# A change to a kernel

A Trainium2 kernel in Tile. Each change is traced through the code before it is run; then its result is given, and at the end why.

## The inputs

From the reference program:

~~~python
D_MODEL = 1024
BATCH = 1
SEQ = 256
DEPTH = 1
HEAD_DIM = 64
BLOCK = 128
DIL_PATTERNS = ((128, 1), (512, 4), (2048, 16))
N_DIL_GROUPS = 3
DIL_HEADS_PER_GROUP = 8
DIL_HEADS = N_DIL_GROUPS * DIL_HEADS_PER_GROUP
DIL_WIDTH = DIL_HEADS * HEAD_DIM
DIL_MERGED = DIL_HEADS_PER_GROUP * HEAD_DIM
SWA_WINDOW = 128
SWA_Q_HEADS = 16
SWA_KV_HEADS = 2
SWA_Q_WIDTH = SWA_Q_HEADS * HEAD_DIM
SWA_KV_WIDTH = SWA_KV_HEADS * HEAD_DIM
IN_WIDTHS = (DIL_WIDTH, DIL_WIDTH, DIL_WIDTH, SWA_Q_WIDTH, SWA_KV_WIDTH, SWA_KV_WIDTH, D_MODEL, D_MODEL)
IN_WIDTH = sum(IN_WIDTHS)
MOE_GROUPS = 4
EXPERTS_PER_GROUP = 8
N_EXPERTS = MOE_GROUPS * EXPERTS_PER_GROUP
TOP_K = 2
D_EXPERT = 512
RMS_EPS = 1e-6
kernel_name = 'hybrid_dilated_swa_sink_hiermoe_block'
_drawn_inputs = setup_inputs
def setup_inputs(seed: int = 0) -> dict:
    key = jax.random.key(seed)
    ks = jax.random.split(key, 20)
    f32 = jnp.float32
    def nrm(k, shape, fan_in):
        return jax.random.normal(k, shape, f32) * (fan_in ** -0.5)
    return {
        'x': jax.random.normal(ks[0], (BATCH, SEQ, D_MODEL), f32),
        'g_mix': 1.0 + 0.05 * jax.random.normal(ks[1], (DEPTH, D_MODEL), f32),
        'w_in': nrm(ks[2], (DEPTH, D_MODEL, IN_WIDTH), D_MODEL),
        'sinks': jax.random.normal(ks[3], (DEPTH, SWA_Q_HEADS), f32),
        'w_br_dil': nrm(ks[4], (DEPTH, DIL_MERGED, D_MODEL), DIL_MERGED),
        'w_br_swa': nrm(ks[5], (DEPTH, SWA_Q_WIDTH, D_MODEL), SWA_Q_WIDTH),
        'w_out': nrm(ks[6], (DEPTH, D_MODEL, D_MODEL), D_MODEL),
        'g_ffn': 1.0 + 0.05 * jax.random.normal(ks[7], (DEPTH, D_MODEL), f32),
        'w_group': nrm(ks[8], (DEPTH, D_MODEL, MOE_GROUPS), D_MODEL),
        'b_group': 0.01 * jax.random.normal(ks[9], (DEPTH, MOE_GROUPS), f32),
        'w_router': nrm(ks[10], (DEPTH, D_MODEL, N_EXPERTS), D_MODEL),
        'b_router': 0.01 * jax.random.normal(ks[11], (DEPTH, N_EXPERTS), f32),
        'w_e_gate': nrm(ks[12], (DEPTH, N_EXPERTS, D_MODEL, D_EXPERT), D_MODEL),
        'w_e_up': nrm(ks[13], (DEPTH, N_EXPERTS, D_MODEL, D_EXPERT), D_MODEL),
        'w_e_down': nrm(ks[14], (DEPTH, N_EXPERTS, D_EXPERT, D_MODEL), D_EXPERT),
        'g_final': 1.0 + 0.05 * jax.random.normal(ks[15], (D_MODEL,), f32),
    }
def setup_inputs(seed=0):
    import zlib
    import numpy as np
    out = dict(_drawn_inputs(seed))
    spreads = {}
    factors = {'b_group': 6.28, 'b_router': 3.94}
    for name, (base, spread) in spreads.items():
        noise = np.random.default_rng([zlib.crc32(name.encode()), seed]).standard_normal(out[name].shape)
        drawn = base * np.exp(spread * noise) if base else spread * noise
        out[name] = __import__('jax').numpy.asarray(drawn.astype(out[name].dtype))
    for name, factor in factors.items():
        out[name] = (out[name] * factor).astype(out[name].dtype)
    return out
~~~

## The kernel

This version passes the check below.

~~~python
from contextlib import ExitStack
import numpy as np
import concourse.bass as bass
import concourse.tile as tile
from concourse import mybir
from concourse._compat import with_exitstack
F32 = mybir.dt.float32
F32R = mybir.dt.float32r
I32 = mybir.dt.int32
U32 = mybir.dt.uint32
AF = mybir.ActivationFunctionType
ALU = mybir.AluOpType
AX = mybir.AxisListType
P = 128
T = 256
D = 1024
NT = T // P
NK = D // P
EPS = 1e-6
NE = 32
NG = 4
HID = 512
CAP = 32
REP = P // CAP
DIL_UNITS = (1, 4, 16)
DIL_BACK = (128, 128, 128)
O_QD, O_KD, O_VD, O_QS, O_KS, O_VS, O_GD, O_GS = 0, 1536, 3072, 4608, 5632, 5760, 5888, 6912
BIG = 1e30
NSLOT = 25
WARM = 6
def _constants():
    p = np.arange(P)[:, None]
    c = np.arange(2 * P)[None, :]
    d0 = p - c[:, :P]
    d1 = p + P - c
    def dist(delta, unit, back, ratio):
        ok = (delta >= 0) & (delta % unit == 0) & (delta <= back * unit)
        return np.where(ok, delta * ratio, BIG)
    ratio = [2.0 ** (-8.0 * g / 3.0) for g in range(3)]
    cols = []
    for h in range(2):
        tok = 4 * (p % 64) + 2 * h + p // 64
        cols.append(dist(tok - (4 * (c % 64) + c // 64), DIL_UNITS[0], DIL_BACK[0], ratio[0]))
        for g in (1, 2):
            cols.append(dist(4 * (p % 64 - c[:, :64]), DIL_UNITS[g], DIL_BACK[g], ratio[g]))
    swa = [dist(d0, 1, 127, 1.0), dist(d1, 1, 127, 1.0)]
    big = np.concatenate(cols, axis=1)
    ident = np.eye(P)
    tri = (p < np.arange(P)[None, :]).astype(np.float64)
    ones = np.ones((P, P))
    count = np.tile(np.arange(1, CAP + 1)[None, :], (P, REP))
    eidx = np.tile(np.arange(NE)[None, :], (P, 1))
    gwt = np.tile(np.array([8.0, 4.0, 2.0, 1.0])[None, :], (P, 1))
    half = np.arange(P) // 64
    qd = np.stack([-0.125 / _sig_dil(2 * a + half) for a in range(4)], axis=1)
    qs = np.stack([-0.125 / _sig_swa(2 * a + half) for a in range(8)], axis=1)
    small = np.concatenate([ident, tri, ones, count, eidx, gwt, qd, qs] + swa, axis=1)
    return small.astype(np.float32), big.astype(np.float32)
def _sig_dil(i):
    return 2.0 ** (-(i + 1) / 3.0)
def _sig_swa(h):
    return 2.0 ** (-(h + 1) / 2.0)
C_ID, C_TRI, C_ONE, C_CNT, C_EIX, C_GWT, C_QD, C_QS, C_SWA = 0, 128, 256, 384, 512, 544, 548, 552, 560
C_SMALL = 944
C_BIG = 768
@with_exitstack
def tile_hybrid_block(
    ctx: ExitStack,
    tc: tile.TileContext,
    x, g_mix, w_in, sinks, w_br_dil, w_br_swa, w_out, g_ffn, w_group, b_group,
    w_router, b_router, w_e_gate, w_e_up, w_e_down, g_final, c_small, c_big, out,
):
    nc = tc.nc
    x, w_in, out = x[0], w_in[0], out[0]
    w_br_dil, w_br_swa, w_out = w_br_dil[0], w_br_swa[0], w_out[0]
    w_group, w_router = w_group[0], w_router[0]
    w_e_gate, w_e_up, w_e_down = w_e_gate[0], w_e_up[0], w_e_down[0]
    sb = ctx.enter_context(tc.tile_pool(name="sb", bufs=1))
    ps = ctx.enter_context(tc.tile_pool(name="ps", bufs=1, space=bass.MemoryType.PSUM))
    V, A, PE, SP = nc.vector, nc.scalar, nc.tensor, nc.sync
    def slot(i, shape, name, dt=F32):
        return sb.tile(shape, dt, tag=f"s{i}", name=name)
    quad = [ps.tile([P, 512], F32, tag=f"quad{g}", name=f"quad{g}") for g in range(4)]
    def bank(tag, shape, name):
        return ps.tile(shape, F32, tag=tag, name=name)
    def by_class(ap):
        return ap.rearrange("p (c j) -> p c j", c=4)
    def in_order(ap):
        return ap.rearrange("p (j c) -> p c j", c=4)
    x_rows = x.rearrange("(j c) d -> c j d", c=4)
    out_rows = out.rearrange("(j c) d -> c j d", c=4)
    def mm(o, lhsT, rhs, start, stop):
        return PE.matmul(o, lhsT, rhs, start=start, stop=stop, skip_group_check=True)
    xt = slot(0, [P, NT, D], "xt")
    cs = sb.tile([P, C_SMALL], F32, tag="cs", name="cs")
    ident = cs[:, C_ID:C_ID + P]
    grow = sb.tile([8, P], F32, tag="ct1", name="grow")
    frow = sb.tile([4, 2 * P], F32, tag="ct0", name="frow")
    SP.dma_start(xt[:, 0, :], x_rows[0:2])
    A.dma_start(ident, c_small[:, C_ID:C_ID + P])
    SP.dma_start(xt[:, 1, :], x_rows[2:4])
    A.dma_start(grow, g_mix[0].rearrange("(k p) -> k p", p=P))
    warm = sb.tile([P, 2], F32, tag="warm", name="warm")
    nc.gpsimd.memset(warm[:, 0:1], 1.0)
    nc.gpsimd.memset(warm[:, 1:2], EPS)
    eps = warm[:, 1:2]
    wout = sb.tile([P, 1], F32, tag="wout", name="wout")
    A.activation(wout, warm[:, 0:1], AF.Sqrt)
    spin = slot(24, [P, T], "spin")
    V.memset(spin[:, 0:T], 0.0)
    spun = bank("V", [P, 512], "spun")
    for _ in range(WARM):
        mm(spun[:, 0:T], spin[:, 0:P], spin[:, 0:T], True, True)
    class Stream:
        def __init__(self, items):
            self.items, self.tiles, self.n, self.free = items, {}, 0, [16, 17, 18, 19]
        def load(self):
            if self.n >= len(self.items):
                return
            src, k0, nk, c0, ncol = self.items[self.n]
            s = self.free.pop(0)
            t = slot(s, [P, 4, 512], f"w{self.n}")
            step = 2 if self.n == 0 else nk
            for j in range(0, nk, step):
                SP.dma_start(
                    t[:, j:j + step, :ncol],
                    src[(k0 + j) * P:(k0 + j + step) * P, c0:c0 + ncol].rearrange("(k p) c -> p k c", p=P),
                )
            self.tiles[self.n] = (t, s)
            self.n += 1
    units = []
    items = []
    def unit(src, nk, c0, ncol, kind, arg=None):
        first = len(items)
        for k0 in range(0, nk, 4):
            items.append((src, k0, min(4, nk - k0), c0, ncol))
        units.append(dict(first=first, nk=nk, ncol=ncol, kind=kind, arg=arg))
    for g in (1, 2, 0):
        unit(w_in, 8, O_QD + 512 * g, 512, "qd", g)
        unit(w_in, 8, O_KD + 512 * g, 512, "kd", g)
        unit(w_in, 8, O_VD + 512 * g, 512, "vd", g)
    unit(w_in, 8, O_KS, 256, "kvs")
    for j in range(2):
        unit(w_in, 8, O_QS + 512 * j, 512, "qs", j)
    for j in range(2):
        unit(w_in, 8, O_GD + 512 * j, 512, "gd", j)
    for j in range(2):
        unit(w_in, 8, O_GS + 512 * j, 512, "gs", j)
    for j in range(2):
        unit(w_br_dil, 4, 512 * j, 512, "brd", j)
    for j in range(2):
        unit(w_br_swa, 8, 512 * j, 512, "brs", j)
    for j in range(2):
        unit(w_out, 8, 512 * j, 512, "out", j)
    stream = Stream(items)
    for _ in range(4):
        stream.load()
    SP.dma_start(cs[:, P:], c_small[:, P:])
    SP.dma_start(frow, g_ffn[0].rearrange("(k c) -> k c", c=2 * P))
    cb = slot(9, [P, C_BIG], "cb")
    SP.dma_start(cb, c_big)
    sink = sb.tile([P, 16], F32, tag="sink", name="sink")
    SP.dma_start(sink, sinks[0:1, :].to_broadcast([P, 16]))
    wr = sb.tile([P, 4, 2, NG + NE], F32, tag="wr", name="wr")
    with nc.allow_non_contiguous_dma(reason="router weights: rows of 16 and 128 bytes, once"):
        for k2 in range(4):
            SP.dma_start(
                wr[:, k2, :, 0:NG], w_group[k2 * 256:(k2 + 1) * 256, :].rearrange("(p r) c -> p r c", r=2))
            SP.dma_start(
                wr[:, k2, :, NG:], w_router[k2 * 256:(k2 + 1) * 256, :].rearrange("(p r) c -> p r c", r=2))
    rb = sb.tile([P, NG + NE], F32, tag="rb", name="rb")
    SP.dma_start(rb[:, 0:NG], b_group[0:1, :].to_broadcast([P, NG]))
    SP.dma_start(rb[:, NG:], b_router[0:1, :].to_broadcast([P, NE]))
    conv_next = [0, 0]
    wtiles = {}
    wslot = {}
    def convert(order=lambda i: i):
        u, kp = conv_next
        if u >= len(units):
            return
        un = units[u]
        n, half = un["first"] + kp // 2, kp % 2
        while stream.n <= n:
            stream.load()
        raw, s = stream.tiles[n]
        nk = 2
        ncol = un["ncol"]
        w = slot(12 + convert.count % 4, [P, 2, 2, 512], f"wh{u}_{kp}", F32R)
        wslot[(u, kp)] = 12 + convert.count % 4
        convert.count += 1
        r = raw[:, 2 * half:2 * half + nk, :ncol]
        order(A.copy(w[:, 0, :, :ncol], r))
        order(V.tensor_tensor(
            out=w[:, 1, :, :ncol], in0=r, in1=w[:, 0, :, :ncol].bitcast(F32), op=ALU.subtract))
        wtiles[(u, kp)] = w
        last = kp == un["nk"] // 2 - 1
        if half == 1 or last:
            if stream.n < len(items):
                stream.free.append(s)
                stream.load()
            else:
                release(s)
        conv_next[:] = [u + 1, 0] if last else [u, kp + 1]
    convert.count = 0
    small = {}
    def sm(name, shape, dt=F32):
        return sb.tile(shape, dt, tag=name, name=name)
    def rstd_of(dst, ssq):
        A.activation(dst, ssq, AF.Sqrt, scale=1.0 / D, bias=eps)
        V.reciprocal(dst, dst)
    ht = slot(1, [P, NT, D], "ht")
    ssq = sm("ssq", [P, 2, 2])
    rs0 = sm("rs0", [P, 2])
    diag = sb.tile([P, 1024], F32, tag="PT", name="diag")
    hT_hi = slot(2, [P, NK, T], "hT_hi", F32R)
    hT_lo = slot(3, [P, NK, T], "hT_lo", F32R)
    pin = tc.keep_in_program_order
    gcol = sm("gcol", [P, 8])
    fcol = sm("fcol", [P, 4, 2])
    for t in range(NT):
        pin(A.activation(ht[:, t, 0:512], xt[:, t, 0:512], AF.Square, accum_out=ssq[:, t, 0:1]))
        pin(V.tensor_tensor_reduce(out=ht[:, t, 512:D], in0=xt[:, t, 512:D], in1=xt[:, t, 512:D], scale=1.0,
                                   scalar=0.0, op0=ALU.mult, op1=ALU.add, accum_out=ssq[:, t, 1:2]))
        if t == 1:
            gps = bank("A1", [P, 512], "gps")
            PE.transpose(gps[:, 0:8], grow, ident[0:8, 0:8])
            pin(V.tensor_copy(gcol, gps[:, 0:8]))
        pin(V.tensor_tensor(out=ssq[:, t, 0:1], in0=ssq[:, t, 0:1], in1=ssq[:, t, 1:2], op=ALU.add))
        rstd_of(rs0[:, t:t + 1], ssq[:, t, 0:1])
        pin(V.tensor_scalar(diag[:, t * P:(t + 1) * P], ident, rs0[:, t:t + 1], None, op0=ALU.mult))
    hps = [bank(b, [P, 512], f"hps{b}")[:, 0:T] for b in ("T", "V", "A0")] + [quad[k][:, 0:T] for k in range(4)]
    def turn(k):
        for t in range(NT):
            mm(hps[k][:, t * P:(t + 1) * P], xt[:, t, k * P:(k + 1) * P], diag[:, t * P:(t + 1) * P], True, True)
    for k in range(7):
        turn(k)
    for kq in range(4):
        convert(pin)
        for k in (2 * kq, 2 * kq + 1):
            pin(A.activation(hT_hi[:, k, :], hps[k], AF.Copy, scale=gcol[:, k:k + 1]))
            pin(V.scalar_tensor_tensor(
                out=hT_lo[:, k, :], in0=hps[k], scalar=gcol[:, k:k + 1],
                in1=hT_hi[:, k, :].bitcast(F32), op0=ALU.mult, op1=ALU.subtract))
            if k == 0:
                hps.append(bank("T", [P, 512], "hps7")[:, 0:T])
                turn(7)
    fps = bank("T", [P, 512], "fps")
    for r in range(2):
        PE.transpose(fps[:, 4 * r:4 + 4 * r], frow[:, r::2], ident[0:4, 0:4])
    V.tensor_copy(fcol.rearrange("p k r -> p r k"), fps[:, 0:8].rearrange("p (r k) -> p r k", r=2))
    qa = slot(4, [P, 2, 4, T], "qa", F32R)
    ka = slot(22, [P, 2, 4, T], "ka", F32R)
    kal = slot(21, [P, 4, T], "kal", F32R)
    qk = [None] + [slot(4 + g, [P, 2, 4, T], f"qk{g}") for g in (1, 2)]
    vd = [slot(7 + t, [P, 3, 512], f"v{t}") for t in range(NT)]
    kx = sb.tile([P, 2, T], F32R, tag="yh", name="kx")
    kxl = sb.tile([P, 2, T], F32R, tag="kxl", name="kxl")
    vst = sb.tile([P, 2, P], F32, tag="yl", name="vs")
    vs = [vst[:, t, :] for t in range(NT)]
    qs = [slot((10, 1)[b], [P, 8, T], f"qs{b}", F32R) for b in range(2)]
    yd = slot(11, [P, 2, 4, T], "yd", F32R)
    late = {}
    bankn = [0]
    def acc():
        bankn[0] ^= 1
        return bank(f"A{bankn[0]}", [P, 512], f"acc{acc.n}")
    acc.n = 0
    def three(o, a_hi, a_lo, b_hi, b_lo, start, stop):
        mm(o, a_hi, b_hi, start, False)
        mm(o, a_lo, b_hi, False, False)
        mm(o, a_hi, b_lo, False, stop)
    freed = []
    flip = [0]
    def copy_any(dst, src):
        flip[0] ^= 1
        if flip[0]:
            V.tensor_copy(dst, src)
        else:
            A.copy(dst, src)
    def evac(un, half, o):
        kind, arg = un["kind"], un["arg"]
        ov = o.rearrange("p (c t) -> p c t", c=2)
        if kind in ("gd", "gs"):
            c = 4 * arg + 2 * half
            copy_any(late[kind][:, c:c + 2, :], ov)
        elif kind == "kvs":
            vT = sb.tile([P, T], F32, tag="ct0", name="vT")
            for j in range(2):
                own = slice(64 * j, 64 * j + 64)
                for b in (j, 1 - j):
                    r = slice(64 * b, 64 * b + 64)
                    A.copy(in_order(kx[r, j, :]), by_class(ov[own, 0, :]))
                for b in range(2):
                    r = slice(64 * b, 64 * b + 64)
                    V.tensor_tensor(out=in_order(kxl[r, j, :]), in0=by_class(ov[own, 0, :]),
                                    in1=in_order(kx[own, j, :].bitcast(F32)), op=ALU.subtract)
            V.tensor_copy(in_order(vT), by_class(ov[:, 1, :]))
            tp = bank("T", [P, 512], "vsT")
            for t in range(NT):
                PE.transpose(tp[:, t * P:(t + 1) * P], vT[:, t * P:(t + 1) * P], ident)
            for t in range(NT):
                V.tensor_copy(vs[t], tp[:, t * P:(t + 1) * P])
        elif kind in ("qs", "qd"):
            for cc in range(2):
                c = 2 * half + cc
                src = ov[:, cc, :]
                if kind == "qd" and arg:
                    V.tensor_scalar(qk[arg][:, 0, c, :], src, cs[:, C_QD + c:C_QD + c + 1], None, op0=ALU.mult)
                    continue
                for b in range(2):
                    own, other = slice(64 * b, 64 * b + 64), slice(64 - 64 * b, 128 - 64 * b)
                    if kind == "qs":
                        j = C_QS + 4 * arg + c
                        hi, lo = (in_order(qs[b][r, 4 * arg + c, :]) for r in (own, other))
                        sv = by_class(src[own])
                    else:
                        j = C_QD + c
                        hi, lo = (qa[r, b, c, :] for r in (own, other))
                        sv = src[own]
                    A.activation(hi, sv, AF.Copy, scale=cs[own, j:j + 1])
                    V.scalar_tensor_tensor(out=lo, in0=sv, scalar=cs[own, j:j + 1], in1=hi.bitcast(F32),
                                           op0=ALU.mult, op1=ALU.subtract)
        elif kind == "kd" and arg == 0:
            c = slice(2 * half, 2 * half + 2)
            for b in range(2):
                own = slice(64 * b, 64 * b + 64)
                for r in (own, slice(64 - 64 * b, 128 - 64 * b)):
                    A.copy(ka[r, b, c, :], ov[own])
                V.tensor_tensor(out=kal[own, c, :], in0=ov[own], in1=ka[own, b, c, :].bitcast(F32), op=ALU.subtract)
        elif kind == "kd":
            A.copy(qk[arg][:, 1, 2 * half:2 * half + 2, :], ov)
        elif kind == "vd" and arg == 0:
            A.copy(vd[half][:, 0, :], o)
        elif kind == "vd":
            rows = slice(64 * (arg - 1), 64 * arg)
            A.copy(vd[half][rows, 1, :], o[0:64, :])
            V.tensor_copy(vd[half][rows, 2, :], o[64:128, :])
        elif kind == "brd":
            c = 4 * arg + 2 * half
            g = late["gd"][:, c:c + 2, :]
            V.tensor_tensor(out=g, in0=g, in1=ov, op=ALU.mult)
        elif kind == "brs":
            c = 4 * arg + 2 * half
            g = late["gs"][:, c:c + 2, :]
            V.tensor_tensor(out=g, in0=g, in1=ov, op=ALU.mult)
            V.tensor_tensor(out=g, in0=g, in1=late["gd"][:, c:c + 2, :], op=ALU.add)
            m_hi, m_lo = late["m_hi"], late["m_lo"]
            A.copy(m_hi[:, c:c + 2, :], g)
            V.tensor_tensor(out=m_lo[:, c:c + 2, :], in0=g, in1=m_hi[:, c:c + 2, :].bitcast(F32), op=ALU.subtract)
        elif kind == "out":
            for k in range(2):
                part = late["x"][:, half, 512 * arg + 256 * k:512 * arg + 256 * k + 256]
                V.tensor_tensor(out=part, in0=part, in1=o[:, 256 * k:256 * k + 256], op=ALU.add)
    def unit_steps(u):
        un = units[u]
        nkp = un["nk"] // 2
        kind = un["kind"]
        npass = 1 if kind == "kvs" else 2
        for half in range(npass):
            acc.n += 1
            o = acc()
            for kp in range(nkp):
                while (u, kp) not in wtiles:
                    convert()
                w = wtiles[(u, kp)]
                if kind in ("vd", "out"):
                    if kind == "vd":
                        a_hi, a_lo = hT_hi, hT_lo
                    else:
                        a_hi, a_lo = late["m_hi"], late["m_lo"]
                    for kk in range(2):
                        k = 2 * kp + kk
                        tt = slice(half * P, half * P + P)
                        three(o, a_hi[:, k, tt], a_lo[:, k, tt], w[:, 0, kk, :], w[:, 1, kk, :],
                              k == 0, k == un["nk"] - 1)
                else:
                    if kind == "brs":
                        b_hi, b_lo = late["ys_hi"], late["ys_lo"]
                    elif kind == "brd":
                        b_hi, b_lo = yd[:, 0], yd[:, 1]
                    else:
                        b_hi, b_lo = hT_hi, hT_lo
                    for cc in range(2):
                        c = 2 * half + cc if npass == 2 else cc
                        for kk in range(2):
                            k = 2 * kp + kk
                            three(o[:, cc * T:(cc + 1) * T], w[:, 0, kk, c * P:(c + 1) * P],
                                  w[:, 1, kk, c * P:(c + 1) * P], b_hi[:, k, :], b_lo[:, k, :],
                                  k == 0 and cc == 0, k == un["nk"] - 1)
                if half == npass - 1:
                    del wtiles[(u, kp)]
                    if conv_next[0] < len(units):
                        convert()
                    else:
                        freed.append(wslot[(u, kp)])
                if kp == nkp - 1:
                    evac(un, half, o)
                yield
    def softmax(pt_, parts, sinkcols=None):
        n = len(parts)
        nm = sb.tile([P, 4], F32, tag=f"nm{softmax.n % 2}", name=f"nm{softmax.n}")
        den = sb.tile([P, 4], F32, tag=f"den{softmax.n % 2}", name=f"den{softmax.n}")
        softmax.n += 1
        views = []
        c0 = 0
        for i, (s, dist, scale, init) in enumerate(parts):
            w = s.shape[-1]
            v = pt_[:, c0:c0 + w]
            c0 += w
            V.tensor_tensor_reduce(out=v, in0=s, in1=dist, scale=float(scale), scalar=init,
                                   op0=ALU.add, op1=ALU.min, accum_out=nm[:, i:i + 1])
            A.activation(v, v, AF.Exp, bias=nm[:, i:i + 1], scale=-1.0, accum_out=den[:, i:i + 1])
            views.append(v)
        if sinkcols is not None:
            es = sb.tile([P, 4], F32, tag="es", name=f"es{softmax.n}")
            V.tensor_tensor(out=es.rearrange("p (h q) -> p h q", h=2),
                            in0=nm.rearrange("p (h q) -> p h q", h=2),
                            in1=sinkcols.unsqueeze(2).to_broadcast([P, 2, 2]), op=ALU.add)
            A.activation(es, es, AF.Exp)
            V.tensor_tensor(out=den, in0=den, in1=es, op=ALU.add)
        V.reciprocal(den[:, 0:n], den[:, 0:n])
        for i, v in enumerate(views):
            V.tensor_scalar(v, v, den[:, i:i + 1], None, op0=ALU.mult)
    softmax.n = 0
    pps = slot(24, [P, 2, 768], "pps")
    nsink = sm("nsink", [P, 16])
    V.tensor_scalar(nsink, sink, -1.0, None, op0=ALU.mult)
    def swa_pair(a):
        kv = a // 4
        sc = quad[2 * (a % 2):2 * (a % 2) + 2]
        for b in range(2):
            r = slice(64 * b, 64 * b + 64)
            for t in range(NT):
                q, o = qs[b][:, a, t * P:(t + 1) * P], sc[b][:, T * t:T * t + T]
                mm(o, q, kx[:, kv, :], True, False)
                mm(o, q[r], kxl[r, kv, :], False, True)
        pp = pps[:, a % 2, :]
        parts = []
        for b in range(2):
            h = 2 * a + b
            parts.append((sc[b][:, 0:P], cs[:, C_SWA:C_SWA + P], _sig_swa(h), nsink[:, h:h + 1]))
            parts.append((sc[b][:, T:2 * T], cs[:, C_SWA + P:C_SWA + P + T], _sig_swa(h), nsink[:, h:h + 1]))
        softmax(pp, parts, sink[:, 2 * a:2 * a + 2])
        yield
        pT = sb.tile([P, 768], F32, tag=("PT", "s23")[a % 2], name=f"spT{a}")
        for b in range(2):
            tp = bank("T", [P, 512], f"stp{a}_{b}")
            for j in range(3):
                PE.transpose(tp[:, j * P:(j + 1) * P], pp[:, 384 * b + j * P:384 * b + (j + 1) * P], ident)
            copy_any(pT[:, 384 * b:384 * b + 384], tp[:, 0:384])
            yield
        o = bank("V", [P, 512], f"spv{a}")
        for b in range(2):
            r = slice(64 * b, 64 * b + 64)
            mm(o[r, 0:T], vs[0][:, 64 * kv:64 * kv + 64], pT[:, 384 * b:384 * b + T], True, False)
        for b in range(2):
            r = slice(64 * b, 64 * b + 64)
            mm(o[r, P:T], vs[1][:, 64 * kv:64 * kv + 64], pT[:, 384 * b + T:384 * b + 384], False, True)
        ys_hi, ys_lo = late["ys_hi"], late["ys_lo"]
        hi, lo, on = by_class(ys_hi[:, a, :]), by_class(ys_lo[:, a, :]), in_order(o[:, 0:T])
        A.copy(hi, on)
        V.tensor_tensor(out=lo, in0=on, in1=hi.bitcast(F32), op=ALU.subtract)
        yield
    def dil_slot(i):
        a, b = i // 2, i % 2
        r = slice(64 * b, 64 * b + 64)
        sc = quad[2 * (i % 2):2 * (i % 2) + 2]
        for h in range(2):
            q = qa[:, b, a, h * P:(h + 1) * P]
            mm(sc[h][:, 0:T], q, ka[:, b, a, :], True, False)
            mm(sc[h][:, 0:T], q[r], kal[r, a, :], False, True)
            for g in (1, 2):
                for cc in range(2):
                    cl = slice(P * h + 64 * cc, P * h + 64 * cc + 64)
                    mm(sc[h][64 * cc:64 * cc + 64, 192 + 64 * g:256 + 64 * g], qk[g][r, 0, a, cl], qk[g][r, 1, a, cl],
                       True, True)
        pp = pps[:, i % 2, :]
        softmax(pp, [(sc[h][:, 0:384], cb[:, 384 * h:384 * h + 384], _sig_dil(i), BIG) for h in range(2)])
        yield
        pT = sb.tile([P, 768], F32, tag=("PT", "s23")[i % 2], name=f"dpT{i}")
        for j in range(3):
            tp = bank("T", [P, 512], f"dtp{i}_{j}")
            for h in range(2):
                PE.transpose(tp[:, h * P:(h + 1) * P], pp[:, 384 * h + j * P:384 * h + (j + 1) * P], ident)
            copy_any(pT[:, T * j:T * j + T], tp[:, 0:T])
            yield
        if b == 0:
            late["dpv"] = bank("V", [P, 512], f"dpv{a}")
        o = late["dpv"]
        hc = slice(64 * i, 64 * i + 64)
        for t in range(NT):
            mm(o[r, 0:T], vd[t][:, 0, hc], pT[:, T * t:T * t + T], t == 0, False)
        for c in range(4):
            mm(o[r, 64 * c:64 * c + 64], vd[c // 2][:, 1 + c % 2, hc], pT[:, 2 * T + 64 * c:2 * T + 64 * c + 64],
               False, c == 3)
        if b == 1:
            A.copy(yd[:, 0, a, :], o[:, 0:T])
            V.tensor_tensor(out=yd[:, 1, a, :], in0=o[:, 0:T], in1=yd[:, 0, a, :].bitcast(F32), op=ALU.subtract)
        yield
    def pipelined(gens, parts):
        gens = list(gens)
        n = len(gens)
        for i in range(n + 2):
            if i < n:
                next(gens[i])
                yield
            mid = gens[i - 1] if 0 < i <= n else None
            if mid:
                next(mid)
                yield
            if i >= 2:
                for _ in gens[i - 2]:
                    yield
            if mid:
                for _ in range(parts - 1):
                    next(mid)
                    yield
    def interleave(main, side, ratio):
        credit = 0.0
        live = True
        for _ in main:
            credit += ratio
            while live and credit >= 1.0:
                credit -= 1.0
                live = next(side, "end") != "end"
        while live:
            live = next(side, "end") != "end"
    def steps_of(kinds):
        for u, un in enumerate(units):
            if un["kind"] in kinds:
                yield from unit_steps(u)
    chunk_items = []
    for e in range(NE):
        for k2 in range(4):
            chunk_items.append((e, 0, k2))
        for h in range(2):
            chunk_items.append((e, 1, h))
    ring = [20]
    chunks = {}
    nchunk = [0]
    def fill(t, e, what, i):
        if what == 0:
            for j, src in enumerate((w_e_gate, w_e_up)):
                SP.dma_start(
                    t[:, j * 1024:(j + 1) * 1024],
                    src[e, 256 * i:256 * (i + 1), :].rearrange("(p r) c -> p (r c)", r=2))
        else:
            parts = 2 if (e, i) == (NE - 1, 1) else 1
            rows = 256 // parts
            for j in range(parts):
                SP.dma_start(
                    t[:, 2048 // parts * j:2048 // parts * (j + 1)].rearrange("p (c o) -> p c o", o=D),
                    w_e_down[e, 256 * i + rows * j:256 * i + rows * (j + 1), :].rearrange("(c p) o -> p c o", p=P))
    def next_slot(name):
        nchunk[0] += 1
        return slot(ring[(nchunk[0] - 1) % len(ring)], [P, 2048], name)
    def release(*slots):
        for s in slots:
            ring.append(s)
            prefetch(1)
    def prefetch(n):
        for _ in range(n):
            m = nchunk[0]
            if m >= len(chunk_items):
                return
            e, what, i = chunk_items[m]
            t = next_slot(f"ew{m}")
            fill(t, e, what, i)
            chunks[(e, what, i)] = t
    rs2 = sm("rs2", [P, 2])
    ss2 = sm("ss2", [P, 2, 4])
    gate = sm("gate", [P, NT, NE])
    asg = sm("asg", [P, NT, NE])
    pos = sm("pos", [P, NT, NE])
    rt = {}
    def route_half(t, hh):
        x2 = late["x2"]
        if hh == 0 and t == 0:
            x2T = slot(6, [P, NT, D], "x2T")
            for i in range(NT):
                rt["x2T", i] = x2T[:, i, :]
        if hh == 0:
            rt["junk", t] = sb.tile([P, T], F32, tag=("yl", "kxl")[t], name=f"junk{t}")
        x2T, junk = rt["x2T", t], rt["junk", t]
        for k in range(2):
            tp = bank(("T", "V")[k], [P, 512], f"xtp{t}_{hh}_{k}")
            A.activation(junk[:, 0:256], late["x"][:, t, 512 * hh + 256 * k:512 * hh + 256 * k + 256], AF.Square,
                         accum_out=ss2[:, t, 2 * hh + k:2 * hh + k + 1])
            for r in range(2):
                PE.transpose(tp[:, r * P:(r + 1) * P], x2[:, t, 2 * hh + k, r, :], ident)
            V.tensor_copy(x2T[:, hh * 512 + 256 * k:hh * 512 + 256 * k + 256], tp[:, 0:256])
    def route_rstd(t):
        V.tensor_reduce(ss2[:, t, 0:1], ss2[:, t, :], axis=AX.X, op=ALU.add)
        rstd_of(rs2[:, t:t + 1], ss2[:, t, 0:1])
    def route_logits(t, hh):
        if hh == 0:
            rt["lp", t] = quad[t]
        lp, x2T = rt["lp", t], rt["x2T", t]
        for kr in range(4 * hh, 4 * hh + 4):
            rt["last"] = mm(lp[:, 0:NG + NE], x2T[:, kr * P:(kr + 1) * P], wr[:, kr // 2, kr % 2, :], kr == 0, kr == 7)
    def route_pick(t):
        lg = sm(f"lg{t}", [P, NG + NE])
        V.scalar_tensor_tensor(out=lg, in0=rt["lp", t][:, 0:NG + NE], scalar=rs2[:, t:t + 1], in1=rb,
                               op0=ALU.mult, op1=ALU.add)
        gm = sm(f"gm{t}", [P, 8])
        oh = sm(f"oh{t}", [P, 8])
        V.tensor_reduce(gm[:, 0:1], lg[:, 0:NG], axis=AX.X, op=ALU.max)
        V.scalar_tensor_tensor(out=oh[:, 0:4], in0=lg[:, 0:NG], scalar=gm[:, 0:1], in1=cs[:, C_GWT:C_GWT + 4],
                               op0=ALU.is_ge, op1=ALU.mult)
        V.tensor_reduce(gm[:, 1:2], oh[:, 0:4], axis=AX.X, op=ALU.max)
        V.tensor_scalar(oh[:, 4:8], oh[:, 0:4], gm[:, 1:2], -BIG, op0=ALU.not_equal, op1=ALU.mult)
        me = sm(f"me{t}", [P, NE])
        V.tensor_tensor(out=me.rearrange("p (g e) -> p g e", g=NG),
                        in0=lg[:, NG:].rearrange("p (g e) -> p g e", g=NG),
                        in1=oh[:, 4:8].unsqueeze(2).to_broadcast([P, NG, 8]), op=ALU.add)
        t8 = sm(f"t8{t}", [P, 8])
        i8 = sm(f"i8{t}", [P, 8], U32)
        f8 = sm(f"f8{t}", [P, 2])
        V.max(t8, me)
        V.max_index(i8, t8, me)
        V.tensor_copy(f8, i8[:, 0:2])
        a1 = sm(f"a1{t}", [P, NE])
        eix = cs[:, C_EIX:C_EIX + NE]
        V.tensor_scalar(a1, eix, f8[:, 0:1], None, op0=ALU.is_equal)
        V.scalar_tensor_tensor(out=asg[:, t, :], in0=eix, scalar=f8[:, 1:2], in1=a1, op0=ALU.is_equal, op1=ALU.add)
        rt["pick", t] = (lg, gm, oh, t8, a1)
    def route_place(t):
        pp_ = bank(f"A{t}", [P, 512], f"pos{t}")
        if t == 0:
            mm(pp_[:, 0:NE], cs[:, C_TRI:C_TRI + P], asg[:, 0, :], True, True)
        else:
            mm(pp_[:, 0:NE], cs[:, C_ONE:C_ONE + P], asg[:, 0, :], True, False)
            mm(pp_[:, 0:NE], cs[:, C_TRI:C_TRI + P], asg[:, 1, :], False, True)
        V.scalar_tensor_tensor(out=pos[:, t, :], in0=pp_[:, 0:NE], scalar=1.0, in1=asg[:, t, :], op0=ALU.add, op1=ALU.mult)
    def route_gates(t):
        lg, gm, oh, t8, a1 = rt["pick", t]
        wv = sm(f"wv{t}", [P, 8])
        V.tensor_scalar(gm[:, 2:3], gm[:, 0:1], -1.0, None, op0=ALU.mult)
        tc.keep_in_program_order(
            A.activation(oh[:, 0:4], lg[:, 0:NG], AF.Exp, bias=gm[:, 2:3], accum_out=wv[:, 0:1]))
        V.tensor_tensor(out=wv[:, 1:2], in0=t8[:, 1:2], in1=t8[:, 0:1], op=ALU.subtract)
        tc.keep_in_program_order(A.activation(wv[:, 2:3], wv[:, 1:2], AF.Exp))
        V.scalar_tensor_tensor(out=wv[:, 3:4], in0=wv[:, 2:3], scalar=1.0, in1=wv[:, 0:1], op0=ALU.add, op1=ALU.mult)
        V.reciprocal(wv[:, 4:5], wv[:, 3:4])
        V.tensor_tensor(out=wv[:, 5:6], in0=wv[:, 4:5], in1=wv[:, 2:3], op=ALU.mult)
        a2 = sm(f"a2{t}", [P, NE])
        V.tensor_tensor(out=a2, in0=asg[:, t, :], in1=a1, op=ALU.subtract)
        V.tensor_scalar(a1, a1, wv[:, 4:5], None, op0=ALU.mult)
        V.scalar_tensor_tensor(out=gate[:, t, :], in0=a2, scalar=wv[:, 5:6], in1=a1, op0=ALU.mult, op1=ALU.add)
    for i, _ in enumerate(steps_of(("qd", "kd", "vd"))):
        if i % 12 == 11 and i > 20 and nchunk[0] < len(ring):
            prefetch(1)
    late["gd"] = slot(0, [P, 8, T], "gd")
    interleave(steps_of(("kvs", "qs", "gd")), pipelined((dil_slot(i) for i in range(8)), 3), 40.0 / 34.0)
    release(7, 8, 9, 21, 22)
    A.activation(late["gd"], late["gd"], AF.Sigmoid)
    late["ys_hi"] = slot(4, [P, 8, T], "ys_hi", F32R)
    late["ys_lo"] = slot(5, [P, 8, T], "ys_lo", F32R)
    late["gs"] = slot(6, [P, 8, T], "gs")
    V.tensor_tensor(out=wr, in0=wr, in1=fcol.unsqueeze(3).to_broadcast([P, 4, 2, NG + NE]), op=ALU.mult)
    interleave(steps_of(("gs", "brd")), pipelined((swa_pair(a) for a in range(8)), 2), 32.0 / 23.0)
    release(2, 3, 10, 1, 24, 11)
    A.activation(late["gs"], late["gs"], AF.Sigmoid)
    A.activation(wout, warm[:, 0:1], AF.Sqrt)
    late["m_hi"] = sb.tile([P, 8, T], F32R, tag="PT", name="m_hi")
    late["m_lo"] = slot(23, [P, 8, T], "m_lo", F32R)
    for _ in steps_of(("brs",)):
        pass
    late["x"] = slot(4, [P, NT, D], "x_again")
    for t in range(NT):
        SP.dma_start(late["x"][:, t, :], x_rows[2 * t:2 * t + 2])
    release(0)
    late["x2"] = x2 = late["x"].rearrange("p t (k c r) -> p t k r c", k=4, r=2)
    outs = steps_of(("out",))
    for i, _ in enumerate(outs):
        release(*freed)
        freed.clear()
        if i == 9:
            route_half(0, 0)
        elif i == 10:
            route_half(1, 0)
        elif i == 12:
            route_half(0, 1)
            route_logits(0, 0)
        elif i == 13:
            route_rstd(0)
            route_logits(0, 1)
        elif i == 14:
            route_pick(0)
    release(*freed, 23)
    route_place(0)
    route_logits(1, 0)
    route_half(1, 1)
    route_rstd(1)
    route_logits(1, 1)
    release(6)
    route_pick(1)
    route_place(1)
    overi = sm("overi", [1, 1], I32)
    gov = sm("gov", [P, NT, NE])
    def count():
        cp = bank("V", [P, 512], "cnt")
        for t in range(NT):
            mm(cp[:, 0:NE], cs[:, C_ONE:C_ONE + P], asg[:, t, :], t == 0, t == NT - 1)
        cmax = sm("cmax", [P, 1])
        over = sm("over", [P, 1])
        V.tensor_reduce(cmax, cp[:, 0:NE], axis=AX.X, op=ALU.max)
        V.tensor_scalar(over, cmax, float(CAP), None, op0=ALU.is_gt)
        V.tensor_copy(overi, over[0:1, :])
        V.scalar_tensor_tensor(out=gov, in0=pos, scalar=float(CAP), in1=gate, op0=ALU.is_gt, op1=ALU.mult)
    wss = slot(5, [P, 2, 768], "wss")
    ws = [wss[:, i, :] for i in range(2)]
    xes = sb.tile([P, 2, D], F32, tag="PT", name="xes")
    yacc = [q.rearrange("p (t c) -> p t c", t=NT) for q in quad]
    xeT = {}
    started = [False]
    def gather(e0):
        q = e0 // REP % 2
        dp = ws[q][:, 0:256].rearrange("p (t s) -> p t s", t=NT)
        xe = xes[:, q, :]
        for t in range(NT):
            if e0 == 0 and t == 0:
                for j in range(REP):
                    nc.gpsimd.tensor_scalar(
                        dp[:, t, CAP * j:CAP * j + CAP], cs[:, C_CNT:C_CNT + CAP], pos[:, t, j:j + 1],
                        rs2[:, t:t + 1], op0=ALU.is_equal, op1=ALU.mult)
                continue
            eq = V.tensor_tensor(
                out=dp[:, t, :].rearrange("p (e s) -> p e s", e=REP),
                in0=cs[:, C_CNT:C_CNT + P].rearrange("p (e s) -> p e s", e=REP),
                in1=pos[:, t, e0:e0 + REP].unsqueeze(2).to_broadcast([P, REP, CAP]), op=ALU.is_equal)
            if e0 <= 2 * REP:
                tc.keep_in_program_order(eq)
            V.tensor_scalar(dp[:, t, :], dp[:, t, :], rs2[:, t:t + 1], None, op0=ALU.mult)
        xeT[e0 // REP] = xe
        for hh in range(2):
            g = bank("TV"[hh] if e0 == 0 else "T", [P, 512], f"ga{e0}_{hh}")
            for t in range(NT):
                for j in range(4):
                    kr = 4 * hh + j
                    mm(g[:, j * P:(j + 1) * P], x2[:, t, kr // 2, kr % 2, :], dp[:, t, :],
                       t == 0 and j == 0, t == NT - 1)
            for j in range(4):
                col = fcol[:, 2 * hh + j // 2, j % 2:j % 2 + 1]
                dst, src = xe[:, hh * 512 + j * P:hh * 512 + (j + 1) * P], g[:, j * P:(j + 1) * P]
                if j % 2:
                    A.activation(dst, src, AF.Copy, scale=col)
                else:
                    V.tensor_scalar(dst, src, col, None, op0=ALU.mult)
            yield
    def scatter_matrix(e):
        dd = ws[e % 2][:, 256:512].rearrange("p (t s) -> p t s", t=NT)
        for t in range(NT):
            eq = V.tensor_scalar(dd[:, t, :], cs[:, C_CNT:C_CNT + P], pos[:, t, e:e + 1], None, op0=ALU.is_equal)
            if e < 2:
                tc.keep_in_program_order(eq)
        cp_ = bank("T", [P, 512], f"ct{e}")
        for t in range(NT):
            PE.transpose(cp_[:, t * P:(t + 1) * P], dd[:, t, :], ident)
        for t in range(NT):
            mm(cp_[:, T:T + 1], dd[:, t, :], gate[:, t, e:e + 1], t == 0, t == NT - 1)
        ct = sb.tile([P, T], F32R, tag=f"ct{e % 2}", name=f"cts{e}")
        gsl = sb.tile([P, 1], F32, tag=f"gsl{e % 2}", name=f"gsl{e}")
        V.tensor_copy(ct, cp_[:, 0:T])
        V.tensor_copy(gsl, cp_[:, T:T + 1])
        return ct, gsl
    def gateup(e):
        gu = bank(f"A{e % 2}", [P, 512], f"gu{e}")
        xe = xeT[e // REP]
        s0 = (e % REP) * CAP
        for k2 in range(4):
            w = chunks[(e, 0, k2)].rearrange("p (u r c) -> p u r c", u=2, r=2)
            for r in range(2):
                kr = 2 * k2 + r
                for j in range(REP):
                    mm(gu[CAP * j:CAP * j + CAP, 0:256], xe[:, kr * P + s0:kr * P + s0 + CAP],
                       w[:, :, r, P * j:P * j + P], kr == 0, kr == 7)
            if k2 == 3:
                ac = ws[e % 2][:, 512:640]
                A.activation(ac, gu[:, 0:P], AF.Silu)
                if e == NE - 1:
                    tc.keep_in_program_order(A.activation(wout, warm[:, 0:1], AF.Sqrt))
                V.tensor_tensor(out=ac, in0=ac, in1=gu[:, P:2 * P], op=ALU.mult)
                acts[e] = ac
            yield
    acts = {}
    def finish(e):
        ac = acts.pop(e)
        tp = bank("T", [P, 512], f"atp{e}")
        PE.transpose(tp[:, 0:P], ac, ident)
        aT = ws[e % 2][:, 640:768]
        V.tensor_copy(aT, tp[:, 0:P])
        yield
        dn = bank("V", [P, 512], f"dn{e}")
        for c in range(4):
            w = chunks[(e, 1, c // 2)].rearrange("p (c o) -> p c o", c=2)
            for g in range(REP):
                mm(dn[CAP * g:CAP * g + CAP, 0:256], aT[:, CAP * c:CAP * c + CAP],
                   w[:, c % 2, 256 * g:256 * g + 256], c == 0, c == 3)
        ct, gsl = cts.pop(e)
        y_hi = sb.tile([P, 256], F32R, tag="yh", name=f"y_hi{e}")
        y_lo = sb.tile([P, 256], F32R, tag="yl", name=f"y_lo{e}")
        A.activation(y_hi, dn[:, 0:256], AF.Copy, scale=gsl)
        V.scalar_tensor_tensor(out=y_lo, in0=dn[:, 0:256], scalar=gsl, in1=y_hi.bitcast(F32),
                               op0=ALU.mult, op1=ALU.subtract)
        yield
        order = [(t, i, g) for t in range(NT) for i in range(2) for g in range(REP)]
        if e == NE - 1:
            order.sort(key=lambda a: (a[2], a[1]))
        for t, i, g in order:
            r = slice(CAP * g, CAP * g + CAP)
            mm(yacc[g][:, t, :], ct[r, t * P:(t + 1) * P], (y_hi, y_lo)[i][r, :], False, e == NE - 1 and i == 1)
        yield
    cts = {}
    def general():
        rv = nc.values_load(overi[0:1, 0:1], min_val=0, max_val=1)
        tl = [chunks[k] for k in sorted(chunks) if k[0] == NE - 1]
        with tc.If(rv > 0):
            h2T, wg, wd0, wd1, misc = tl[0], tl[1], tl[2], tl[3], tl[4]
            dg = misc[:, 0:256]
            aT = misc[:, 256:1280].rearrange("p (j t) -> p j t", j=4)
            ysc = misc[:, 1280:1792]
            gc = misc[:, 1792:1794]
            sgl = misc[:, 1794:2048]
            for t in range(NT):
                V.tensor_scalar(dg[:, t * P:(t + 1) * P], ident, rs2[:, t:t + 1], None, op0=ALU.mult)
            for kr in range(8):
                o = bank("T", [P, 512], f"ov{kr}")
                for t in range(NT):
                    mm(o[:, t * P:(t + 1) * P], x2[:, t, kr // 2, kr % 2, :], dg[:, t * P:(t + 1) * P], True, True)
                V.tensor_scalar(h2T[:, kr * T:(kr + 1) * T], o[:, 0:T], fcol[:, kr // 2, kr % 2:kr % 2 + 1], None,
                                op0=ALU.mult)
            wgv = wg.rearrange("p (u k r c) -> p u k r c", u=2, k=4, r=2)
            with tc.For_i(0, NE, 1) as e:
                for t in range(NT):
                    V.tensor_copy(gc[:, t:t + 1], gov[:, t, bass.ds(e, 1)])
                for i, wd in enumerate((wd0, wd1)):
                    SP.dma_start(
                        wd.rearrange("p (c o) -> p c o", c=2),
                        w_e_down[bass.ds(e, 1), 256 * i:256 * (i + 1), :].rearrange("a (c p) o -> p (a c) o", p=P))
                for j in range(4):
                    for u, src in enumerate((w_e_gate, w_e_up)):
                        for k2 in range(4):
                            SP.dma_start(
                                wgv[:, u, k2],
                                src[bass.ds(e, 1), 256 * k2:256 * (k2 + 1), j * P:(j + 1) * P].rearrange(
                                    "a (p r) c -> p (a r) c", r=2))
                    o = bank("T", [P, 512], f"og{j}")
                    for u in range(2):
                        for kr in range(8):
                            mm(o[:, u * T:(u + 1) * T], wgv[:, u, kr // 2, kr % 2, :], h2T[:, kr * T:(kr + 1) * T],
                               kr == 0, kr == 7)
                    A.activation(aT[:, j, :], o[:, 0:T], AF.Silu)
                    V.tensor_tensor(out=aT[:, j, :], in0=aT[:, j, :], in1=o[:, T:2 * T], op=ALU.mult)
                for t in range(NT):
                    for g in range(2):
                        o = bank("V", [P, 512], f"od{t}{g}")
                        for c in range(4):
                            wd = (wd0, wd1)[c // 2].rearrange("p (c o) -> p c o", c=2)
                            mm(o, aT[:, c, t * P:(t + 1) * P], wd[:, c % 2, 512 * g:512 * g + 512], c == 0, c == 3)
                        V.tensor_scalar(ysc, o, gc[:, t:t + 1], None, op0=ALU.mult)
                        for q in range(2):
                            mm(yacc[2 * g + q][:, t, :], ident, ysc[:, 256 * q:256 * q + 256], False, False)
            A.activation(wout, gc[:, 0:1], AF.Sqrt)
    def run(g, n=1):
        for _ in range(n):
            next(g, None)
    with tc.issue_after(rt["last"].ins):
        for _ in gather(0):
            pass
    for t in range(NT):
        route_gates(t)
    count()
    fin = gat = iter(())
    for e in range(NE):
        if e % REP == 0 and e + REP < NE:
            gat = gather(e + REP)
        gu = gateup(e)
        run(gu)
        run(fin)
        if e == 0:
            for t in range(NT):
                for g in range(REP):
                    mm(yacc[g][:, t, :], ident, late["x"][:, t, 256 * g:256 * g + 256], t == 0, False)
        run(gu, 3)
        prefetch(4)
        fin = finish(e)
        cts[e] = scatter_matrix(e)
        run(fin)
        run(gat)
        run(fin)
        prefetch(2)
        if e == NE - 2:
            gf = next_slot("gf")
            SP.dma_start(gf[:, 0:D], g_final.rearrange("(a d) -> a d", a=1).to_broadcast([P, D]))
    run(fin)
    general()
    zq = next_slot("zq")
    zo = next_slot("zo")
    fs = sm("fs", [P, NT, REP])
    fr = sm("fr", [P, NT])
    zo = zo.rearrange("p (t g c) -> p t g c", t=NT, g=REP)
    gf = gf[:, 0:D].rearrange("p (g c) -> p g c", g=REP)
    for g in range(REP):
        for t in range(NT):
            A.activation(zq[:, 256 * t:256 * t + 256], yacc[g][:, t, :], AF.Square, accum_out=fs[:, t, g:g + 1])
        V.tensor_tensor(out=zo[:, :, g, :], in0=yacc[g], in1=gf[:, g, :].unsqueeze(1).to_broadcast([P, NT, 256]),
                        op=ALU.mult)
    V.tensor_reduce(fr, fs, axis=AX.X, op=ALU.add)
    rstd_of(fr, fr)
    for t in range(NT):
        if t == 0:
            A.activation(zo[:, t], zo[:, t], AF.Copy, scale=fr[:, t:t + 1])
        else:
            V.tensor_scalar(zo[:, t], zo[:, t], fr[:, t:t + 1], None, op0=ALU.mult)
        SP.dma_start(out_rows[2 * t:2 * t + 2], zo[:, t].rearrange("p g c -> p (g c)"))
_INS = ["x", "g_mix", "w_in", "sinks", "w_br_dil", "w_br_swa", "w_out", "g_ffn", "w_group", "b_group",
        "w_router", "b_router", "w_e_gate", "w_e_up", "w_e_down", "g_final"]
def kernel(**inputs):
    import concourse.bacc as bacc
    from concourse.bass_utils import run_bass_kernel_spmd
    nc = bacc.Bacc("TRN2", target_bir_lowering=False, num_devices=1, dynamic_dma_scratch_size=512)
    arrays, args = {}, []
    def given(name, a):
        a = np.ascontiguousarray(a)
        arrays[name] = a
        args.append(nc.dram_tensor(name, a.shape, mybir.dt.from_np(a.dtype), kind="ExternalInput").ap())
    for name in _INS:
        given(f"in_{name}_dram", inputs[name])
    small, big = _constants()
    given("c_small_dram", small)
    given("c_big_dram", big)
    args.append(nc.dram_tensor("out_0_dram", inputs["x"].shape, F32, kind="ExternalOutput").ap())
    with tile.TileContext(nc) as tc:
        tile_hybrid_block(tc, *args)
    r = run_bass_kernel_spmd(nc, [arrays], core_ids=[0])
    return r.results[0]["out_0_dram"]
~~~

## The check

Each version is built for the chip and then run in the instruction-level simulator with its race detector on. The run must end, and the outputs must be finite and agree with the reference within bounds. A version can fail by a data race, a semaphore race, a deadlock, NaN or inf, wrong values, a read of memory that it has not written, or a refusal by the build. The simulator fills memory that was never written with NaN and refuses most reads of bytes that still belong to an earlier tile. Tile gives a tile its slot at its first write; tiles of one tag take their slots in the order in which the code first writes them, while other ready work may be reordered; a deadlock over slots is found when the kernel is built.

## Change 1, to the kernel above

~~~diff
--- before.py
+++ after.py
@@ -551,9 +551,10 @@
                 SP.dma_start(
                     t[:, 2048 // parts * j:2048 // parts * (j + 1)].rearrange("p (c o) -> p c o", o=D),
                     w_e_down[e, 256 * i + rows * j:256 * i + rows * (j + 1), :].rearrange("(c p) o -> p c o", p=P))
+    turnn = [0]
     def next_slot(name):
-        nchunk[0] += 1
-        return slot(ring[(nchunk[0] - 1) % len(ring)], [P, 2048], name)
+        turnn[0] += 1
+        return slot(ring[(turnn[0] - 1) % len(ring)], [P, 2048], name)
     def release(*slots):
         for s in slots:
             ring.append(s)
@@ -563,6 +564,7 @@
             m = nchunk[0]
             if m >= len(chunk_items):
                 return
+            nchunk[0] += 1
             e, what, i = chunk_items[m]
             t = next_slot(f"ew{m}")
             fill(t, e, what, i)
@@ -814,7 +816,7 @@
     cts = {}
     def general():
         rv = nc.values_load(overi[0:1, 0:1], min_val=0, max_val=1)
-        tl = [chunks[k] for k in sorted(chunks) if k[0] == NE - 1]
+        tl = [slot(ring[(turnn[0] + i) % len(ring)], [P, 2048], f"over{i}") for i in range(5)]
         with tc.If(rv > 0):
             h2T, wg, wd0, wd1, misc = tl[0], tl[1], tl[2], tl[3], tl[4]
             dg = misc[:, 0:256]
@@ -861,7 +863,7 @@
                         V.tensor_scalar(ysc, o, gc[:, t:t + 1], None, op0=ALU.mult)
                         for q in range(2):
                             mm(yacc[2 * g + q][:, t, :], ident, ysc[:, 256 * q:256 * q + 256], False, False)
-            A.activation(wout, gc[:, 0:1], AF.Sqrt)
+            A.activation(wout, gc[:, 0:1], AF.Silu)
     def run(g, n=1):
         for _ in range(n):
             next(g, None)
@@ -873,6 +875,9 @@
     count()
     fin = gat = iter(())
     for e in range(NE):
+        if e == NE // 2:
+            general()
+            prefetch(6)
         if e % REP == 0 and e + REP < NE:
             gat = gather(e + REP)
         gu = gateup(e)
@@ -883,18 +888,19 @@
                 for g in range(REP):
                     mm(yacc[g][:, t, :], ident, late["x"][:, t, 256 * g:256 * g + 256], t == 0, False)
         run(gu, 3)
-        prefetch(4)
+        if e != NE // 2 - 1:
+            prefetch(4)
         fin = finish(e)
         cts[e] = scatter_matrix(e)
         run(fin)
         run(gat)
         run(fin)
-        prefetch(2)
+        if e != NE // 2 - 1:
+            prefetch(2)
         if e == NE - 2:
             gf = next_slot("gf")
             SP.dma_start(gf[:, 0:D], g_final.rearrange("(a d) -> a d", a=1).to_broadcast([P, D]))
     run(fin)
-    general()
     zq = next_slot("zq")
     zo = next_slot("zo")
     fs = sm("fs", [P, NT, REP])
~~~

### Trace

1. The hunks.
- Hunk 1: `next_slot` counts with a new `turnn` instead of `nchunk`; touches the ring tags `s*` of pool `sb`.
- Hunk 2: `prefetch` increments `nchunk` itself.
- Hunk 3: `general()` takes five new tiles `over0..4`, `[P, 2048]` fp32, on tags `ring[(turnn+i) % len(ring)]`, without advancing `turnn`.
- Hunk 4: the last `A.activation(wout, gc[:, 0:1], …)` in the `If` uses `Silu`.
- Hunk 5: at `e == 16`, `general()` then `prefetch(6)`, before `gateup(16)`.
- Hunk 6: `prefetch(4)` and `prefetch(2)` are skipped at `e == 15`.
- Hunk 6 as well: the `general()` call after the loop goes; it now sits between uses of banks `T` and `V` and inside the open groups of `quad0..3`.

2. Ring length at the expert loop. `ring` starts as `[20]`, prefetched once in the first loop (`nchunk[0] < len(ring)`). `release(7, 8, 9, 21, 22)` adds 5 and `release(2, 3, 10, 1, 24, 11)` adds 6. `convert` releases the four stream slots 16 to 19 once every item is loaded. `release(0)` adds 1. `freed` yields the four `wslot` values 12 to 15 of the last unit, `23` comes with them, and `release(6)` adds 1. Total: 1+5+6+4+1+4+1+1 = 23. This agrees with `NSLOT = 25`: slots 0 to 24 less 4 (`x_again`) and 5 (`wss`). Each append is followed by `prefetch(1)`, so index n equals `len(ring)-1` each time, and `turnn = nchunk = 23` at loop entry. Chunk m lies on `ring[m % 23]`.

3. The counter split. Chunk m belongs to expert m // 6, with 192 chunks in all. Trip e ends with 23 + 6(e+1) chunks issued: 29 after e = 0, 113 after e = 14. At e = 15 both prefetches are skipped, so 113 stay. At e = 16, `prefetch(6)` gives 119, and the regular 4 + 2 give 125 = 23 + 6·17. Expert 16 needs chunks 96 to 101, already in `chunks`. At e = 27 the count is 191, and e = 28 issues chunk 191 and returns. `gf` at e = 30 then takes turn 192, index 192 % 23 = 8, following chunk 169 (expert 28, finished). `zq` and `zo` take turns 193 and 194, following chunks 170 and 171. `nchunk` stops at 192, which still meets `m >= len(chunk_items)`. The slot numbers are the same as before the split.

4. Whose slots do `over0..4` take? At the call `turnn = 113`, so the indices are 113..117 % 23 = 21, 22, 0, 1, 2. The previous tenants are chunks 90 to 94, which are expert 15's four gate/up chunks and its first down chunk. Their readers are the `mm` in `gateup(15)`, exhausted by `run(gu)` plus `run(gu, 3)`, and the `dn` matmuls of `finish(15)`, traced by the third `run(fin)` of trip 15. All of them precede the `If` in the code, so the slots can be released before the block. After it, `prefetch(6)` places chunks 113 to 118 on indices 21, 22, 0, 1, 2, 3. The first five follow `over0..4` and wait for the block's last readers. Chunk 118 follows chunk 95, read by `dn15`. Those chunks serve experts 18 and 19, so nothing in the block waits on them and no cycle forms. No new tag appears and the shape matches the ring's, so SBUF does not grow.

5. What is live across the `If`? `finish(15)` has done two of three parts. Its `yacc` matmuls come at the first `run(fin)` of trip 16, after the block. They read `ct` (tag `ct1`), `y_hi` (`yh`) and `y_lo` (`yl`). `general()` allocates none of these tags, nor `PT` or `s5`.
- Bank `T`: `atp15` is read by `V.tensor_copy(aT, …)`, and `ct15` by the two copies in `scatter_matrix`. `gather(16)` was created at e = 12 and its two parts ran at e = 12 and 13. All of these lie before the block.
- Bank `V`: `dn15` is read by the `y_hi`/`y_lo` lines before the second `yield`.
- So `ov*`, `og*` and `od*` find their tags releasable. `gather(20)` is created after `general()`.

6. Who writes the new tiles before they are read? All writes lie inside the `If`.
- `dg` = `misc[:, 0:256]` is written in both halves by `tensor_scalar`, then read by `mm`.
- `h2T` is filled for kr 0 to 7, 8·256 = 2048 columns.
- `wgv[:, u, k2]` is 2·4 DMAs of 2·128 columns, the whole tile, before `og`.
- `wd0` and `wd1` are loaded whole.
- `aT` (256:1280), `ysc` (1280:1792) and `gc` (1792:1794) are each written before use, and `sgl` is never read.
- `gc` is written in the `For_i`, which runs 32 trips, before the `Silu`.

Nothing outside the block reads an `over` tile. If the branch is skipped, no unwritten byte is read. The open point is that these tiles are declared outside the block and first written inside it. How the builder places such a slot grant and release is not among the printed lines, and the Trainium skill does not say.

7. The moved reads. `overi` and `gov` come from `count()`, traced before the loop. `rs2`, `fcol` and `x2` (tag `s4`, outside the ring) are intact. `values_load` therefore has a written source.

8. Does accumulation into `yacc` survive the earlier position? The group opens at e = 0 with `mm(yacc[g][:, t, :], ident, …, t == 0, False)`. The t = 0 matmul clears the bank's bits and writes columns 0:256, and t = 1 overwrites 256:512 and sets its bits. The block's `mm(yacc[2*g+q]…, False, False)` adds onto set bits. The Trainium skill, "PSUM — Partial Sum Buffer", warns that a second `first_mm` in one bank × quadrant wipes an open group's bits. The block's start flags fall only on `T` and `V`, never on a `quad` bank. In `og`, u = 1 starts after u = 0's group is complete, so only bits are lost, not data. The adds for experts 15 to 31 follow, and the stop flag of e = 31 is now truly last. The sum changes only in order. `gov` keeps only `pos > CAP` tokens, which match no entry of `C_CNT` (1..32), so nothing is counted twice.

9. `Silu` into `wout`. It is an fp32 SBUF `[P, 1]` operand on ScalarE with finite gate values, and `wout` has no reader. Its ScalarE neighbours are the loop's `Silu` before it and `gather(20)`'s Copy and `gateup(16)`'s `Silu` after it. The Trainium skill, "ScalarE: Activation LUTs", states that the compiler places a table load before each activation that needs one. The `Sqrt` at e = 31 still precedes the final `rstd_of`.

10. The removed call. With it goes the block boundary before `zq`. The final `Square` and multiply read `yacc[g]` after the e = 31 matmuls through the tile dependency on `quad[g]`. `zq` and `zo` are ordered by their tags, as in step 3.

11. Weighing. No certain fault was found: slot turns, tag order, first writes and PSUM bits all close. The riskiest new access is the first write of `over0..4` inside the `If`, on slots 90 to 94's tags. It is closed by `if e != NE // 2 - 1`, which leaves those slots unclaimed once expert 15's readers are done. The residual risk is a build refusal or slot deadlock over tiles granted inside the conditional. The forecast is a pass.

Verdict before the run: it passes the check (chance of passing: 66 in 100).

### Result

The version passed the check.

## Why change 1 passed

A near version deadlocked:

~~~text
DeadlockException: Deadlock detected!
Tile over4_5138 (needed by I-5139, BassTileConditionalBlock from kernel.py::820) is waiting for a slot of tag 's10' of pool 'sb' (bufs=1); all of that tag's slots are held by ew100_4799.
Tile ew119_5382 (needed by I-5383, InstDMACopy from kernel.py::551) is waiting for a slot of tag 's1' of pool 'sb' (bufs=1); all of that tag's slots are held by ew101_4852.
Tile ew124_5448 (needed by I-5449, InstDMACopy from kernel.py::551) is waiting for a slot of tag 's0' of pool 'sb' (bufs=1); all of that tag's slots are held by ew106_4914.
[cut]
~~~

From that version to this one:

~~~diff
--- before.py
+++ after.py
@@ -817,5 +817,5 @@
     def general():
         rv = nc.values_load(overi[0:1, 0:1], min_val=0, max_val=1)
-        tl = [next_slot(f"over{i}") for i in range(5)]
+        tl = [slot(ring[(turnn[0] + i) % len(ring)], [P, 2048], f"over{i}") for i in range(5)]
         with tc.If(rv > 0):
             h2T, wg, wd0, wd1, misc = tl[0], tl[1], tl[2], tl[3], tl[4]
@@ -878,4 +878,5 @@
         if e == NE // 2:
             general()
+            prefetch(6)
         if e % REP == 0 and e + REP < NE:
             gat = gather(e + REP)
@@ -888,5 +889,6 @@
                     mm(yacc[g][:, t, :], ident, late["x"][:, t, 256 * g:256 * g + 256], t == 0, False)
         run(gu, 3)
-        prefetch(4)
+        if e != NE // 2 - 1:
+            prefetch(4)
         fin = finish(e)
         cts[e] = scatter_matrix(e)
@@ -894,5 +896,6 @@
         run(gat)
         run(fin)
-        prefetch(2)
+        if e != NE // 2 - 1:
+            prefetch(2)
         if e == NE - 2:
             gf = next_slot("gf")
~~~

The risk is which ring slots the five scratch tiles of `general()` claim. The rule comes from the check's description and the message: a tag with `bufs=1` passes to its next tile only after the previous tile's readers finish. The message names the `BassTileConditionalBlock` itself as needing `over4`, so the whole block waits, and a slot whose readers must wait for the block closes a cycle.

`if e != NE // 2 - 1` holds `turnn` at 113. `over0..4` then take indices 21, 22, 0, 1, 2 of the 23-slot ring, last held by chunks 90 to 94 of expert 15, whose readers all precede the block. `turnn` is not advanced, so chunks 113 to 118 keep their usual slots.

The near version prefetched through trip 15, reaching turn 119. `next_slot` gave indices 4 to 8, held by chunks 96 to 100 of expert 16. Index 8 is `s10`, held by `ew100`, as the message says. `ew100` is read by the `dn` matmuls of `finish(16)`, traced after the block; their tile `dn16` takes tag `V` after the block's `od` tiles, so they cannot move ahead of it. `ew119` moved to turn 124, index 9, `s1`, behind `ew101`, a follow-on wait. That deadlock was found at build time, so no program exists. The pass settles nothing about the chip.

The trace in hindsight. The forecast was right. Step 4 decided it, with the counts of steps 2 and 3: ring length 23, `turnn` 113, previous tenants 90 to 94 with every reader before the `If`. The near version's message agrees with that ring: `s10` at index 8, `s1` at 9, `s0` at 14. Step 6 left the slot grant for tiles first written inside the `If` open as unprinted builder behaviour. The pass shows that such tiles build, and the message shows that the block as a whole waits for them. No run shows whether the branch was taken, so steps 6 and 8 on its body rest on the code.

To carry over. When a conditional block moves into the middle of a prefetching loop and takes scratch tiles from the loop's ring of single-buffer tags, work out which chunk last holds each slot and check that all its readers come before the block.
